# A change to a kernel

A Trainium2 kernel in Tile for eight cores. Each change is traced through the code before it is run; then its result is given, and at the end why.

## The inputs

From the reference program:

~~~python
D_MODEL = 1024
BATCH = 1
SEQ = 1024
DEPTH = 1
DEC_BATCH = 1
DEC_SEQ = 512
PAST_LEN = 128
A_HEADS = 8
A_HEAD_DIM = 128
A_WIDTH = A_HEADS * A_HEAD_DIM
B_WIDTH = D_MODEL
CONV_WIDTH = 3
CHUNK = 64
EPS = 1e-6
F_MIN = 1e-20
SPLIT_WIDTHS = (A_WIDTH, A_WIDTH, A_WIDTH, A_WIDTH, A_WIDTH, B_WIDTH, B_WIDTH, B_WIDTH, B_WIDTH, D_MODEL, D_MODEL)
PROJ_WIDTH = sum(SPLIT_WIDTHS)
SPLIT_POINTS = tuple(sum(SPLIT_WIDTHS[:j + 1]) for j in range(len(SPLIT_WIDTHS) - 1))
kernel_name = "hgrn2_shortconv_gated_hybrid_encoder"
_drawn_inputs = setup_float32
def setup_float32(seed: int = 0) -> dict:
    key = jax.random.key(0)
    ks = jax.random.split(key, 14)
    f32 = jnp.float32
    nrm = jax.random.normal
    return {
        "x_prompt": nrm(ks[0], (BATCH, SEQ, D_MODEL), f32),
        "x_sample": nrm(ks[1], (DEC_BATCH, DEC_SEQ, D_MODEL), f32),
        "norm_g": 1.0 + 0.05 * nrm(ks[2], (DEPTH, D_MODEL), f32),
        "w_in": nrm(ks[3], (DEPTH, D_MODEL, PROJ_WIDTH), f32) * (D_MODEL ** -0.5),
        "lb_fwd": 1.0 + 0.1 * nrm(ks[4], (DEPTH, A_WIDTH), f32),
        "lb_bwd": 1.0 + 0.1 * nrm(ks[5], (DEPTH, A_WIDTH), f32),
        "hnorm_g": 1.0 + 0.05 * nrm(ks[6], (DEPTH, A_WIDTH), f32),
        "conv_w": nrm(ks[7], (DEPTH, CONV_WIDTH, B_WIDTH), f32) * (CONV_WIDTH ** -0.5),
        "conv_b": 0.02 * nrm(ks[8], (DEPTH, B_WIDTH), f32),
        "w_a": nrm(ks[9], (DEPTH, A_WIDTH, D_MODEL), f32) * (A_WIDTH ** -0.5),
        "w_b": nrm(ks[10], (DEPTH, B_WIDTH, D_MODEL), f32) * (B_WIDTH ** -0.5),
        "w_o": nrm(ks[11], (DEPTH, D_MODEL, D_MODEL), f32) * (D_MODEL ** -0.5),
        "final_g": 1.0 + 0.05 * nrm(ks[12], (D_MODEL,), f32),
    }
def setup_float32(seed=0):
    import zlib
    import numpy as np
    out = dict(_drawn_inputs(seed))
    spreads = {}
    factors = {'hnorm_g': 3.718, 'conv_b': 8.0}
    for name, (base, spread) in spreads.items():
        noise = np.random.default_rng([zlib.crc32(name.encode()), seed]).standard_normal(out[name].shape)
        drawn = base * np.exp(spread * noise) if base else spread * noise
        out[name] = __import__('jax').numpy.asarray(drawn.astype(out[name].dtype))
    for name, factor in factors.items():
        out[name] = (out[name] * factor).astype(out[name].dtype)
    return out
def setup_inputs():
    return {k: jnp.asarray(v).astype(jnp.bfloat16) for k, v in setup_float32(0).items()}
~~~

## The kernel

This version passes the check below.

~~~python
from contextlib import ExitStack
import ml_dtypes
import numpy as np
import concourse.bass as bass
from concourse import mybir
BF = mybir.dt.bfloat16
F32 = mybir.dt.float32
U8 = mybir.dt.uint8
ACT = mybir.ActivationFunctionType
ALU = mybir.AluOpType
ENG = mybir.EngineType
D = 1024
KT = 8
EPS = 1e-6
F_MIN = 1e-20
LEVELS = (1, 2, 4, 8, 16, 32, 64)
ALL = [list(range(8))]
S_Q, S_FF, S_FB, S_I, S_ZA, S_CB, S_CC, S_CX, S_ZB = range(9)
def input_shard_spec():
    return {}
def _ap(t, off, dims):
    a = t[:]
    return bass.AP(a.tensor, a.offset + off, [list(a.ap[0])] + [list(d) for d in dims])
def kernel(tc, ins, outs):
    nc = tc.nc
    pid = nc.sync.partition_id()
    gpid = nc.gpsimd.partition_id()
    masks_np = np.zeros((128, 5, 128), np.uint8)
    s_i = np.arange(128)[:, None]
    t_i = np.arange(128)[None, :]
    for li, b in enumerate(LEVELS[:5]):
        masks_np[:, li, :] = ((s_i // b) ^ 1) == (t_i // b)
    masks_d = nc.inline_tensor(masks_np, name="lvl_masks")
    ident_d = nc.inline_tensor(np.eye(128, dtype=ml_dtypes.bfloat16), name="ident_c")
    pair_d = nc.inline_tensor(((s_i % 64) == (t_i % 64)).astype(np.float32), name="pair_c")
    groups = [(0, 0), (0, 512), (1, 0)]
    xin = (ins["x_prompt"], ins["x_sample"])
    with ExitStack() as es:
        cp = es.enter_context(tc.sbuf_pool(name="const", bufs=1))
        wp = es.enter_context(tc.sbuf_pool(name="work", bufs=2))
        pp = es.enter_context(tc.psum_pool(name="ps", bufs=2))
        es.enter_context(tc.manual_schedule(engines={ENG.PE, ENG.Pool, ENG.SP}))
        def scr(name):
            return wp.tile([128, 512], BF, name=name, tag="scr", bufs=7)
        def sc_tile(shape):
            return pp.tile(shape, F32, name="sc", bufs=2)
        def after(engine, tile_ap, dep_ap):
            engine.tensor_copy(tile_ap, dep_ap)
        xo_p = cp.tile([128, D], BF, name="xo_p")
        xo_s = cp.tile([64, D], BF, name="xo_s")
        for b in range(2):
            nc.sync.dma_start(out=xo_p[b * 64:(b + 1) * 64], in_=xin[0][0, bass.ds(pid * 64 + b * 512, 64), :])
        nc.sync.dma_start(out=xo_s[:], in_=xin[1][0, bass.ds(pid * 64, 64), :])
        gb = cp.tile([128, D], BF, name="gb")
        nc.scalar.dma_start(out=gb[:], in_=ins["norm_g"][0].unsqueeze(0).to_broadcast([128, D]))
        ident = cp.tile([128, 128], BF, name="ident")
        nc.scalar.dma_start(out=ident[:], in_=ident_d[:, :])
        wv = ins["w_in"][0].rearrange("(k p) (s c) -> p k s c", p=128, s=11)
        w9 = [cp.tile([128, KT, 128], BF, name=f"w9_{s}", tag=f"w9_{s}") for s in range(9)]
        def load_w9(s):
            nc.sync.dma_start(out=w9[s][:], in_=wv[:, :, s, bass.ds(pid * 128, 128)])
        ones = cp.tile([128, 128], BF, name="ones")
        neghalf = cp.tile([128, 4], F32, name="neghalf")
        warm = cp.tile([128, 4], BF, name="warm")
        nc.vector.memset(neghalf[:], -0.5)
        nc.vector.memset(ones[:], 1.0)
        nc.scalar.activation(warm[:], neghalf[:], ACT.Sigmoid)
        w_g = [cp.tile([128, KT, D], BF, name=f"w_g{h}", tag=f"big{h}") for h in range(2)]
        wgv = ins["w_in"][0].rearrange("(k p) c -> p k c", p=128)
        NE = 4
        for h in range(2):
            nc.sync.dma_start(out=w_g[0][:, h * 4:h * 4 + 4, :NE * 128], in_=wgv[:, h * 4:h * 4 + 4, 9 * D:9 * D + NE * 128])
        load_w9(S_Q)
        hme = cp.tile([128, KT, 192], BF, name="hme")
        hT = [cp.tile([128, KT, 512], BF, name=f"hT{g}", tag=f"hT{g}") for g in range(3)]
        own = ((xo_p, 128, 0), (xo_s, 64, 128))
        xn = [wp.tile([128, D], BF, name="xn_p", tag="y1p", bufs=1), wp.tile([128, D], BF, name="xn_s", tag="y1s", bufs=1)]
        for j, (xo, n, off) in enumerate(own):
            ss = wp.tile([128, 1], F32, name="ss", bufs=2)
            junk = wp.tile([128, D], BF, name="junk", bufs=1)
            nc.scalar.activation(junk[:n], xo[:n], ACT.Square, accum_out=ss[:n])
            nc.vector.tensor_tensor(xn[j][:n], xo[:n], gb[:n], ALU.mult)
            ms = wp.tile([128, 1], F32, name="ms", bufs=2)
            nc.vector.tensor_scalar(ms[:n], ss[:n], 1.0 / D, EPS, ALU.mult, ALU.add)
            rs = wp.tile([128, 1], F32, name="rs", bufs=2)
            nc.gpsimd.tensor_tensor(rs[:n], ms[:n], neghalf[:n, 0:1], ALU.pow)
            nc.vector.tensor_scalar(xn[j][:n], xn[j][:n], rs[:n], None, ALU.mult)
            tp = pp.tile([128, KT, n], BF, name="tp", bufs=1) if j == 0 else pp.tile([128, KT, n], BF, name="sc", bufs=2)
            for k in range(KT):
                nc.tensor.transpose(tp[:, k, :], xn[j][:n, k * 128:(k + 1) * 128], ident[:n, :n])
            nc.vector.tensor_copy(hme[:, 0:4, off:off + n], tp[:, 0:4, :])
            nc.scalar.activation(hme[:, 4:8, off:off + n], tp[:, 4:8, :], ACT.Copy)
        after(nc.vector, w9[S_FF][:, 0, 0:1], hme[:, 0, 0:1])
        for s in (S_FF, S_FB, S_I):
            load_w9(s)
        masks = cp.tile([128, 5, 128], U8, name="masks")
        nc.sync.dma_start(out=masks[:], in_=masks_d[:, :, :])
        gates = [cp.tile([128, 16, 128], BF, name="gt_p"), cp.tile([128, 16, 64], BF, name="gt_s")]
        NT = (128, 64)
        OFF = (0, 128)
        def pj(shape):
            return pp.tile(shape, F32, name="pj", bufs=3)
        def u_gate(j, m0, nm):
            ps = pj([128, nm, NT[j]])
            for h in range(nm):
                m = m0 + h
                for k in range(KT):
                    nc.tensor.matmul(ps[:, h, :], w_g[m // 8][:, k, (m % 8) * 128:(m % 8 + 1) * 128],
                                     hme[:, k, OFF[j]:OFF[j] + NT[j]], start=(k == 0), stop=(k == KT - 1))
            nc.scalar.activation(gates[j][:, m0:m0 + nm, :], ps[:], ACT.Sigmoid)
        with tc.collective(replica_groups=ALL, shared_outs=[h[:] for h in hT], sems=3) as cc:
            def bc(g):
                return cc.remote_dma_broadcast_einops(hT[g][:], hme[:, :, g * 64:(g + 1) * 64], remote_sem=cc.sems[g],
                                                      repeat="R p k t -> S p k (R t)")
            i0 = bc(0)
            u_gate(0, 0, 4)
            u_gate(1, 0, 4)
            hold = cp.tile([128, 4], BF, name="hold")
            nc.gpsimd.tensor_copy(hold[:, 0:1], gates[1][:, 0, 0:1])
            i1 = bc(1)
            i2 = bc(2)
            cc.wait_inc(cc.sems[0], i0, acquire=[hT[0][:]])
            cc.wait_inc(cc.sems[1], i1, acquire=[hT[1][:]])
            cc.wait_inc(cc.sems[2], i2, acquire=[hT[2][:]])
        after(nc.vector, w9[S_CX][:, 0, 0:1], hT[0][:, 0, 0:1])
        for s in (S_CX, S_CC, S_CB):
            load_w9(s)
        for h in range(2):
            nc.sync.dma_start(out=w_g[0][:, h * 4:h * 4 + 4, NE * 128:], in_=wgv[:, h * 4:h * 4 + 4, 9 * D + NE * 128:10 * D])
        hg = cp.tile([128, 1], F32, name="hg")
        cw = cp.tile([128, 3], F32, name="cw")
        cb = cp.tile([128, 1], F32, name="cb")
        nc.gpsimd.dma_start(out=cw[:], in_=ins["conv_w"][0].rearrange("t c -> c t")[bass.ds(gpid * 128, 128), :])
        nc.gpsimd.dma_start(out=cb[:], in_=ins["conv_b"][0, bass.ds(gpid * 128, 128)].rearrange("(p o) -> p o", o=1))
        nc.gpsimd.dma_start(out=hg[:], in_=ins["hnorm_g"][0, bass.ds(gpid * 128, 128)].rearrange("(p o) -> p o", o=1))
        for k in range(0, KT, 2):
            nc.sync.dma_start(out=w_g[1][:, k:k + 2], in_=wgv[:, k:k + 2, 10 * D:])
        for s in (S_ZB, S_ZA):
            load_w9(s)
        w_t = {}
        for n in ("w_b", "w_a"):
            w_t[n] = cp.tile([128, KT, D], BF, name=n)
            wd = ins[n][0].rearrange("(k p) c -> p k c", p=128)
            for k in range(0, KT, 2):
                nc.sync.dma_start(out=w_t[n][:, k:k + 2], in_=wd[:, k:k + 2])
        pair = cp.tile([128, 128], F32, name="pair")
        nc.sync.dma_start(out=pair[:], in_=pair_d[:, :])
        xs2 = cp.tile([128, 512], BF, name="xs2")
        for h in range(2):
            nc.sync.dma_start(out=xs2[h * 64:(h + 1) * 64], in_=xin[1][0, bass.ds(pid * 64, 64), h * 512:(h + 1) * 512])
        def proj(g, s):
            ps = pj([128, 512])
            for k in range(KT):
                nc.tensor.matmul(ps[:], w9[s][:, k, :], hT[g][:, k, :], start=(k == 0), stop=(k == KT - 1))
            return ps
        q_sb, Q, K, DL, v_sb, A, Ktok = {}, {}, {}, {}, {}, {}, {}
        def u_q(g):
            q_sb[g] = cp.tile([128, 512], BF, name=f"q{g}")
            nc.scalar.activation(q_sb[g][:], proj(g, S_Q)[:], ACT.Copy, scale=128.0 ** -0.5)
            Q[g] = cp.tile([128, 2, 512], BF, name=f"Q{g}")
            K[g] = cp.tile([128, 2, 512], BF, name=f"K{g}")
            DL[g] = {1: wp.tile([128, 2, 512], F32, name="D_1", bufs=2)}
        def u_f(g, s, di, ki):
            ps = proj(g, s)
            d = DL[g][1][:, di, :]
            nc.scalar.activation(d, ps[:], ACT.Sigmoid)
            nc.scalar.activation(K[g][:, ki, :], ps[:], ACT.Sigmoid, scale=-1.0)
            nc.vector.tensor_scalar(d, d, F_MIN, None, ALU.max)
            nc.vector.tensor_tensor(Q[g][:, di, :], q_sb[g][:], d, ALU.mult)
        kks = {}
        def u_kk(g):
            kks[g] = scr("kk")
            nc.vector.tensor_tensor(kks[g][:], K[g][:, 0, :], K[g][:, 1, :], ALU.add)
            d_next(g, 1)
        def u_v(g):
            u_kk(g)
            ps = pj([128, 4, 128])
            for i in range(4):
                for k in range(KT):
                    nc.tensor.matmul(ps[:, i, :], hT[g][:, k, i * 128:(i + 1) * 128], w9[S_I][:, k, :],
                                     start=(k == 0), stop=(k == KT - 1))
            v_sb[g] = cp.tile([128, 4, 128], BF, name=f"v{g}")
            nc.scalar.activation(v_sb[g][:], ps[:], ACT.Copy)
        cu = [cp.tile([128, 1026], BF, name="cu_p"), cp.tile([128, 514], BF, name="cu_s")]
        for seq, n in ((0, 1024), (1, 512)):
            nc.vector.memset(cu[seq][:, 0:1], 0.0)
            nc.vector.memset(cu[seq][:, n + 1:n + 2], 0.0)
        cx, cv = {}, {}
        ub = cp.tile([128, 8, 192], BF, name="ub")
        ua = [cp.tile([128, 8, 128], BF, name="ua_p"), cp.tile([128, 8, 64], BF, name="ua_s")]
        sza = {}
        def u_cx(g):
            cx[g] = scr("cx")
            nc.scalar.activation(cx[g][:], proj(g, S_CX)[:], ACT.Copy)
        def u_cc(g):
            seq, t0 = groups[g]
            nc.vector.tensor_tensor(cu[seq][:, 1 + t0:513 + t0], proj(g, S_CC)[:], cx[g][:], ALU.mult)
        def u_cb(g):
            seq, t0 = groups[g]
            u = cu[seq]
            t1 = wp.tile([128, 512], F32, name="cv1", bufs=1)
            nc.scalar.activation(t1[:], u[:, t0 + 1:t0 + 513], ACT.Identity, bias=cb[:], scale=cw[:, 1:2])
            nc.vector.scalar_tensor_tensor(t1[:], u[:, t0:t0 + 512], cw[:, 0:1], t1[:], ALU.mult, ALU.add)
            t3 = scr("cv3")
            nc.vector.scalar_tensor_tensor(t3[:], u[:, t0 + 2:t0 + 514], cw[:, 2:3], t1[:], ALU.mult, ALU.add)
            ps = proj(g, S_CB)
            cv[g] = scr("cv4")
            nc.vector.tensor_tensor(cv[g][:], ps[:], t3[:], ALU.mult)
        def u_zb(g):
            ps = proj(g, S_ZB)
            sg = scr("szb")
            nc.scalar.activation(sg[:], ps[:], ACT.Silu)
            r = lambda a: a.rearrange("p (a b) -> p a b", b=64)
            nc.vector.tensor_tensor(ub[:, :, g * 64:(g + 1) * 64], r(cv[g][:]), r(sg[:]), ALU.mult)
        def u_za(g):
            sza[g] = cp.tile([128, 512], BF, name=f"sza{g}")
            nc.scalar.activation(sza[g][:], proj(g, S_ZA)[:], ACT.Silu)
        def t_diag(g):
            kk = kks[g]
            sc = sc_tile([128, 4, 128])
            for c in range(4):
                sl = slice(c * 128, (c + 1) * 128)
                nc.tensor.matmul(sc[:, c, :], kk[:, sl], q_sb[g][:, sl], start=True, stop=True)
            A[g] = cp.tile([128, 4, 128], BF, name=f"A{g}")
            nc.scalar.activation(A[g][:], sc[:], ACT.Copy)
        def d_next(g, b):
            nb = 512 // b
            nxt = wp.tile([128, 2, nb // 2], F32, name=f"D_{2 * b}", bufs=2 if b < 64 else 3)
            v = DL[g][b][:].rearrange("p d (j two) -> p d j two", two=2)
            nc.vector.tensor_tensor(nxt[:], v[:, :, :, 0], v[:, :, :, 1], ALU.mult)
            DL[g][2 * b] = nxt
        def t_level(g, li):
            b = LEVELS[li]
            nb = 512 // b
            sc = sc_tile([128, 4, 128])
            for c in range(4):
                for p in range(2):
                    o = c * 128 + (1 - p) * b
                    nc.tensor.matmul(_ap(sc, o, [[2 * b, 64 // b], [1, b]]), K[g][:, p, c * 128:(c + 1) * 128],
                                     _ap(Q[g], (1 - p) * 512 + o, [[2 * b, 64 // b], [1, b]]), start=True, stop=True)
            dd = [[512 + b, 2], [2 * b, nb // 2], [1, b]]
            qm = _ap(DL[g][b], 1, [[nb - 1, 2], [2, nb // 2], [0, b]])
            km = _ap(DL[g][b], nb + 1, [[-(nb + 1), 2], [2, nb // 2], [0, b]])
            nc.vector.tensor_tensor(_ap(Q[g], 0, dd), _ap(Q[g], 0, dd), qm, ALU.mult)
            nc.gpsimd.tensor_tensor(_ap(K[g], 0, dd), _ap(K[g], 0, dd), km, ALU.mult)
            if b < 64:
                d_next(g, 2 * b)
            if b <= 16:
                nc.vector.copy_predicated(A[g][:], masks[:, li, :].unsqueeze(1).to_broadcast([128, 4, 128]), sc[:])
            else:
                for i in range(128 // b):
                    rows = slice(i * b, (i + 1) * b)
                    cols = slice((i ^ 1) * b, ((i ^ 1) + 1) * b)
                    nc.scalar.activation(A[g][rows, :, cols], sc[rows, :, cols], ACT.Copy)
        def t_ktok(g):
            kt = pp.tile([128, 8, 128], BF, name="tp", bufs=1)
            for p in range(2):
                for c in range(4):
                    nc.tensor.transpose(kt[:, p * 4 + c, :], K[g][:, p, c * 128:(c + 1) * 128], ident[:])
            Ktok[g] = wp.tile([128, 8, 128], BF, name="Ktok", bufs=2)
            nc.scalar.activation(Ktok[g][:], kt[:], ACT.Copy)
        o_ps, S = {}, {}
        def t_av(g):
            o_ps[g] = pp.tile([128, 4, 128], F32, name="o", bufs=2)
            for c in range(4):
                nc.tensor.matmul(o_ps[g][:, c, :], v_sb[g][:, c, :], A[g][:, c, :], start=(c == 0), stop=False,
                                 skip_group_check=True)
        prevS = {}
        def t_state(g, p, first, last):
            t = sc_tile([128, 4, 128])
            order = list(range(4)) if p == 0 else list(range(3, -1, -1))
            if last:
                order_kv = order[:-1]
            else:
                order_kv = order
            for c in order_kv:
                nc.tensor.matmul(t[:, c, :], Ktok[g][:, p * 4 + c, :], v_sb[g][:, c, :], start=True, stop=True)
            if first:
                prevS[p] = None
            for c in order:
                S[g, c, p] = prevS[p]
                if c not in order_kv:
                    break
                new = wp.tile([128, 128], BF, name=f"S{p}", bufs=8)
                if prevS[p] is None:
                    nc.vector.tensor_copy(new[:], t[:, c, :])
                else:
                    nc.vector.scalar_tensor_tensor(new[:], prevS[p][:], DL[g][128][:, 1 - p, c:c + 1], t[:, c, :],
                                                   ALU.mult, ALU.add)
                prevS[p] = new
        def t_inter(g):
            todo = [(c, p) for c in range(4) for p in range(2) if S[g, c, p] is not None]
            for n, (c, p) in enumerate(todo):
                nc.tensor.matmul(o_ps[g][:, c, :], S[g, c, p][:], Q[g][:, 1 - p, c * 128:(c + 1) * 128], start=False,
                                 stop=(n == len(todo) - 1), skip_group_check=True)
        ot, dg = {}, {}
        def t_o1(g):
            o = o_ps[g]
            sq = scr("sq")
            nc.scalar.activation(sq[:], o[:].rearrange("p a b -> p (a b)"), ACT.Square)
            ot[g] = scr("ot")
            nc.vector.scalar_tensor_tensor(ot[g][:], o[:].rearrange("p a b -> p (a b)"), hg[:], sza[g][:], ALU.mult, ALU.mult)
            sqs[g] = sq
        sqs = {}
        def t_ssq(g):
            sq = sqs[g]
            sp = sc_tile([128, 4])
            for c in range(4):
                nc.tensor.matmul(sp[:, c:c + 1], sq[:, c * 128:(c + 1) * 128], ones[:, 0:1], start=True, stop=True)
            ms = wp.tile([128, 4], F32, name="oms")
            nc.vector.tensor_scalar(ms[:], sp[:], 1.0 / 128, EPS, ALU.mult, ALU.add)
            rs = wp.tile([128, 4], F32, name="ors")
            nc.gpsimd.tensor_tensor(rs[:], ms[:], neghalf[:], ALU.pow)
            dg[g] = scr("dg")
            nc.vector.tensor_tensor(dg[g][:].rearrange("p (a b) -> p a b", a=4), ident[:].unsqueeze(1).to_broadcast([128, 4, 128]),
                                    rs[:].unsqueeze(2).to_broadcast([128, 4, 128]), ALU.mult)
        def t_o2(g):
            rb = sc_tile([128, 512])
            nc.tensor.matmul(rb[:], ones[:], dg[g][:], start=True, stop=True)
            dst = ua[0][:, :, g * 64:(g + 1) * 64] if g < 2 else ua[1][:]
            r = lambda a: a.rearrange("p (a b) -> p a b", b=64)
            nc.vector.tensor_tensor(dst, r(ot[g][:]), r(rb[:]), ALU.mult)
        ra = [cp.tile([128, 8, 128], BF, name="ra_p", tag="w9_0"), cp.tile([128, 8, 64], BF, name="ra_s", tag="w9_1")]
        rbp = cp.tile([128, 8, 192], BF, name="rb")
        for f in (u_q, lambda g: u_f(g, S_FF, 1, 0), lambda g: u_f(g, S_FB, 0, 1), u_v):
            f(0)
        P = 2.1
        U = lambda f, g: [(P, lambda: f(g))]
        pr = lambda g: U(u_q, g) + [(P, lambda: u_f(g, S_FF, 1, 0)), (P, lambda: u_f(g, S_FB, 0, 1))] + U(u_v, g)
        cxc = lambda g: U(u_cx, g) + U(u_cc, g)
        units = (pr(1) + cxc(0) + cxc(1) + pr(2) + U(u_cb, 0) + U(u_cb, 1) + cxc(2) + U(u_cb, 2) + U(u_za, 0) + U(u_za, 1)
                 + U(u_zb, 0) + U(u_zb, 1) + U(u_zb, 2) + U(u_za, 2))
        units += [(P / 2, lambda m=m: u_gate(0, m, 2)) for m in (4, 6, 8, 10, 12, 14)]
        sec = es.enter_context(ExitStack())
        box = {}
        def enter():
            box["cc"] = sec.enter_context(tc.collective(replica_groups=ALL, shared_outs=[ra[0][:], ra[1][:], rbp[:]], sems=3))
        def send(dst, src, i):
            cc = box["cc"]
            box[i] = cc.remote_dma_broadcast_einops(dst[:], src[:], remote_sem=cc.sems[i], rearrange="R p S f -> S p R f")
        def arrive(dst, i):
            box["cc"].wait_inc(box["cc"].sems[i], box[i], acquire=[dst[:]])
        clock = [0.0]
        def fill(until):
            while units and clock[0] + units[0][0] / 2 < until:
                c, f = units.pop(0)
                f()
                clock[0] += c
        STEP = 2.25
        now = 0.0
        extra = {
            8: [lambda: t_ktok(0)], 9: [lambda: t_av(0)], 10: [lambda: t_state(0, 0, True, False)],
            16: [lambda: t_ktok(1), enter], 17: [lambda: t_av(1), lambda: t_state(1, 1, True, False)],
            18: [lambda: t_state(1, 0, False, True)], 19: [lambda: t_state(0, 1, False, True)],
            20: [lambda: t_inter(0), lambda: t_o1(0)], 21: [lambda: t_inter(1), lambda: t_o1(1), lambda: t_ssq(0)],
            22: [lambda: t_ssq(1)], 23: [lambda: t_o2(0), lambda: send(rbp, ub, 0)],
        }
        for i in range(24):
            g, l = divmod(i, 8)
            if l == 0:
                t_diag(g)
            else:
                t_level(g, l - 1)
            for f in extra.get(i, ()):
                f()
            now += STEP
            fill(now)
        w_t["w_o"] = [cp.tile([128, 4, D], BF, name=f"w_o{h}", tag=f"hT{h}") for h in range(2)]
        for h in range(2):
            after(nc.gpsimd, w_t["w_o"][h][:, 0, 0:1], ua[0][:, 0, 0:1])
        wod = ins["w_o"][0].rearrange("(k p) c -> p k c", p=128)
        for h in range(2):
            for k in range(0, 4, 2):
                nc.sync.dma_start(out=w_t["w_o"][h][:, k:k + 2], in_=wod[:, h * 4 + k:h * 4 + k + 2])
        fg = cp.tile([128, D], BF, name="fg", tag="w9_5")
        nc.sync.dma_start(out=fg[:], in_=ins["final_g"][:].unsqueeze(0).to_broadcast([128, D]))
        fgs = cp.tile([128, 512], BF, name="fgs", tag="w9_6")
        for h in range(2):
            nc.sync.dma_start(out=fgs[h * 64:(h + 1) * 64],
                              in_=ins["final_g"][h * 512:(h + 1) * 512].unsqueeze(0).to_broadcast([64, 512]))
        tb = [cp.tile([128, KT, 128], BF, name="tb_p", tag="w9_2"), cp.tile([128, KT, 64], BF, name="tb_s", tag="w9_3")]
        mg = [cp.tile([128, KT, 128], BF, name="mg_p", tag="w9_4"), cp.tile([128, KT, 64], BF, name="mg_s", tag="w9_7")]
        def u_pb(j, m0, nm):
            n = NT[j]
            ps = pj([128, nm, n])
            for h in range(nm):
                m = m0 + h
                for k in range(KT):
                    nc.tensor.matmul(ps[:, h, :], w_t["w_b"][:, k, m * 128:(m + 1) * 128], rbp[:, k, OFF[j]:OFF[j] + n],
                                     start=(k == 0), stop=(k == KT - 1))
            nc.vector.tensor_tensor(tb[j][:, m0:m0 + nm, :], ps[:], gates[j][:, 8 + m0:8 + m0 + nm, :], ALU.mult)
        def u_pa(j, m0, nm):
            n = NT[j]
            ps = pj([128, nm, n])
            for h in range(nm):
                m = m0 + h
                for k in range(KT):
                    nc.tensor.matmul(ps[:, h, :], w_t["w_a"][:, k, m * 128:(m + 1) * 128], ra[j][:, k, :],
                                     start=(k == 0), stop=(k == KT - 1))
            t = scr("mt")
            tv = _ap(t, 0, [[n, nm], [1, n]])
            nc.vector.tensor_tensor(tv, ps[:], gates[j][:, m0:m0 + nm, :], ALU.mult)
            nc.vector.tensor_tensor(mg[j][:, m0:m0 + nm, :], tv, tb[j][:, m0:m0 + nm, :], ALU.add)
        wo = lambda k, sl: w_t["w_o"][k // 4][:, k % 4, sl]
        yall = [cp.tile([128, 8, D], BF, name="yall_p", tag="big0"), cp.tile([128, 8, 512], BF, name="yall_s", tag="big1")]
        y = [cp.tile([128, D], BF, name="y_p", tag="w9_8"), cp.tile([128, 512], BF, name="y_s")]
        def more():
            if units:
                units.pop(0)[1]()
        t_ktok(2)
        more()
        t_o2(1)
        send(ra[0], ua[0], 1)
        t_av(2)
        t_state(2, 0, True, True)
        t_state(2, 1, True, True)
        more()
        more()
        t_inter(2)
        t_o1(2)
        more()
        t_ssq(2)
        more()
        more()
        u_gate(1, 4, 4)
        t_o2(2)
        while units:
            more()
        arrive(rbp, 0)
        send(ra[1], ua[1], 2)
        arrive(ra[0], 1)
        u_pb(0, 0, 4)
        u_pb(0, 4, 4)
        u_pa(0, 0, 4)
        u_pa(0, 4, 4)
        arrive(ra[1], 2)
        sec.close()
        y1 = wp.tile([128, D], F32, name="y1p", tag="y1p", bufs=1)
        ssq = wp.tile([128, 2], F32, name="ssq")
        for h in range(2):
            sl = slice(h * 512, (h + 1) * 512)
            ps = pj([128, 512])
            for k in range(KT):
                nc.tensor.matmul(ps[:], mg[0][:, k, :], wo(k, sl), start=(k == 0), stop=(k == KT - 1))
            nc.vector.tensor_tensor(y1[:, sl], ps[:], xo_p[:, sl], ALU.add)
            jk = scr("jk")
            nc.scalar.activation(jk[:], y1[:, sl], ACT.Square, accum_out=ssq[:, h:h + 1])
        st = wp.tile([128, 1], F32, name="st")
        nc.vector.tensor_tensor(st[:], ssq[:, 0:1], ssq[:, 1:2], ALU.add)
        nc.vector.tensor_scalar(st[:], st[:], 1.0 / D, EPS, ALU.mult, ALU.add)
        rs = wp.tile([128, 1], F32, name="yrs")
        nc.gpsimd.tensor_tensor(rs[:], st[:], neghalf[:, 0:1], ALU.pow)
        nc.vector.scalar_tensor_tensor(y[0][:], y1[:], rs[:], fg[:], ALU.mult, ALU.mult)
        with tc.collective(replica_groups=ALL, shared_outs=[yall[0][:], yall[1][:]], sems=2) as cc:
            i0 = cc.remote_dma_broadcast_einops(yall[0][:], y[0][:], remote_sem=cc.sems[0], repeat="R p f -> S p R f")
            u_gate(1, 8, 4)
            u_gate(1, 12, 4)
            u_pb(1, 0, 4)
            u_pb(1, 4, 4)
            u_pa(1, 0, 4)
            u_pa(1, 4, 4)
            ps = pj([128, 512])
            for k in range(KT):
                for h in range(2):
                    nc.tensor.matmul(ps[h * 64:(h + 1) * 64], mg[1][:, k, :], wo(k, slice(h * 512, (h + 1) * 512)),
                                     start=(k == 0), stop=(k == KT - 1))
            y1s = wp.tile([128, 512], F32, name="y1s", tag="y1s", bufs=1)
            nc.vector.tensor_tensor(y1s[:], ps[:], xs2[:], ALU.add)
            ssq = wp.tile([128, 1], F32, name="ssqs")
            jk = scr("jk")
            nc.scalar.activation(jk[:], y1s[:], ACT.Square, accum_out=ssq[:])
            sp = sc_tile([128, 1])
            nc.tensor.matmul(sp[:], pair[:], ssq[:], start=True, stop=True)
            st = wp.tile([128, 1], F32, name="sts")
            nc.vector.tensor_scalar(st[:], sp[:], 1.0 / D, EPS, ALU.mult, ALU.add)
            rs = wp.tile([128, 1], F32, name="yrss")
            nc.gpsimd.tensor_tensor(rs[:], st[:], neghalf[:, 0:1], ALU.pow)
            nc.vector.scalar_tensor_tensor(y[1][:], y1s[:], rs[:], fgs[:], ALU.mult, ALU.mult)
            i1 = cc.remote_dma_broadcast_einops(yall[1][:], y[1][:], remote_sem=cc.sems[1], repeat="R p f -> S p R f")
            cc.wait_inc(cc.sems[0], i0, acquire=[yall[0][:]])
            for b in range(2):
                nc.sync.dma_start(out=outs[0][0, b * 512:(b + 1) * 512].rearrange("(r p) f -> p r f", p=64),
                                  in_=yall[0][b * 64:(b + 1) * 64])
            cc.wait_inc(cc.sems[1], i1, acquire=[yall[1][:]])
            for h in range(2):
                nc.sync.dma_start(out=outs[1][0, :, h * 512:(h + 1) * 512].rearrange("(r p) f -> p r f", p=64),
                                  in_=yall[1][h * 64:(h + 1) * 64])
~~~

## The check

Each version is built for the chip and then run in the instruction-level simulator with its race detector on. The run must end, and the outputs must be finite and agree with the reference within bounds. A version can fail by a data race, a semaphore race, a deadlock, NaN or inf, wrong values, a read of memory that it has not written, or a refusal by the build. The simulator fills memory that was never written with NaN and refuses most reads of bytes that still belong to an earlier tile. Tile gives a tile its slot at its first write; tiles of one tag take their slots in the order in which the code first writes them, while other ready work may be reordered; a deadlock over slots is found when the kernel is built.

## Change 1, to the kernel above

~~~diff
--- before.py
+++ after.py
@@ -330,7 +330,7 @@
         cxc = lambda g: U(u_cx, g) + U(u_cc, g)
         units = (pr(1) + cxc(0) + cxc(1) + pr(2) + U(u_cb, 0) + U(u_cb, 1) + cxc(2) + U(u_cb, 2) + U(u_za, 0) + U(u_za, 1)
                  + U(u_zb, 0) + U(u_zb, 1) + U(u_zb, 2) + U(u_za, 2))
-        units += [(P / 2, lambda m=m: u_gate(0, m, 2)) for m in (4, 6, 8, 10, 12, 14)]
+        late = [(P / 2, lambda m=m: u_gate(0, m, 2)) for m in (4, 6, 8, 10, 12, 14)]
         sec = es.enter_context(ExitStack())
         box = {}
         def enter():
@@ -352,8 +352,8 @@
             8: [lambda: t_ktok(0)], 9: [lambda: t_av(0)], 10: [lambda: t_state(0, 0, True, False)],
             16: [lambda: t_ktok(1), enter], 17: [lambda: t_av(1), lambda: t_state(1, 1, True, False)],
             18: [lambda: t_state(1, 0, False, True)], 19: [lambda: t_state(0, 1, False, True)],
-            20: [lambda: t_inter(0), lambda: t_o1(0)], 21: [lambda: t_inter(1), lambda: t_o1(1), lambda: t_ssq(0)],
-            22: [lambda: t_ssq(1)], 23: [lambda: t_o2(0), lambda: send(rbp, ub, 0)],
+            21: [lambda: t_inter(0), lambda: t_o1(0)], 22: [lambda: t_inter(1), lambda: t_o1(1), lambda: t_ssq(0)],
+            23: [lambda: t_ssq(1), lambda: send(rbp, ub, 0)],
         }
         for i in range(24):
             g, l = divmod(i, 8)
@@ -404,18 +404,19 @@
         wo = lambda k, sl: w_t["w_o"][k // 4][:, k % 4, sl]
         yall = [cp.tile([128, 8, D], BF, name="yall_p", tag="big0"), cp.tile([128, 8, 512], BF, name="yall_s", tag="big1")]
         y = [cp.tile([128, D], BF, name="y_p", tag="w9_8"), cp.tile([128, 512], BF, name="y_s")]
+        units += late
         def more():
-            if units:
-                units.pop(0)[1]()
+            units.pop(0)[1]()
         t_ktok(2)
         more()
+        t_o2(0)
         t_o2(1)
         send(ra[0], ua[0], 1)
-        t_av(2)
         t_state(2, 0, True, True)
         t_state(2, 1, True, True)
         more()
         more()
+        t_av(2)
         t_inter(2)
         t_o1(2)
         more()
@@ -424,8 +425,6 @@
         more()
         u_gate(1, 4, 4)
         t_o2(2)
-        while units:
-            more()
         arrive(rbp, 0)
         send(ra[1], ua[1], 2)
         arrive(ra[0], 1)
~~~

### Trace

**Step 1. The hunks.**
- Hunk 1: the six `u_gate(0, m, 2)` closures go to `late` instead of `units`. Touches "pj" PSUM order, `gates[0]`, `w_g`.
- Hunk 2: `t_inter(0)`/`t_o1(0)` move from 20 to 21; `t_inter(1)`/`t_o1(1)`/`t_ssq(0)` from 21 to 22; `t_ssq(1)` from 22 to 23. `t_o2(0)` leaves the loop; `send(rbp, ub, 0)` stays at 23. Touches tags "scr", "sc", "o", and `ua[0]`.
- Hunk 3: `units += late`; `more()` loses its guard; `t_o2(0)` is placed before `t_o2(1)`; `t_av(2)` moves behind both `t_state(2, ...)`.
- Hunk 4: `while units: more()` is removed.

**Step 2. Does the unguarded `units.pop(0)` run on an empty list, or leave gates unrun?**
`units` now holds 4+2+2+4+2+2+1+2+3+1 = 23 entries of cost 2.1. Entry n is issued in trip i once 2.1n + 1.05 < 2.25(i+1). Entry 0 goes at i=0; entry 11 (`u_v(2)`, 24.15) at i=10; entry 22 (47.25) at i=20 or 21, depending on rounding. All 23 are gone by 54, so `units` is empty after the loop and `late` adds 6. The `more()` calls are 1 after `t_ktok(2)`, 2 after the states, 1 after `t_o1(2)` and 2 after `t_ssq(2)`, which makes 6. The pops match exactly, so removing the drain loop loses nothing. The gates for m=4..14 are all written before `u_pb(0, ...)` and `u_pa(0, ...)` read `gates[0]`.

**Step 3. Are the operands of the moved loop calls ready?**
`t_o1(0)` needs `sza[0]`, entry 17 (36.75), issued at i=16; `sza[1]`, entry 18, comes at i=17. `send(rbp, ub, 0)` needs `u_zb(2)`, entry 21 (45.15), at i=20. `enter` opens the collective at 16. `S[0, c, 1]` is filled by `t_state(0, 1, ...)` at 19, before `t_inter(0)` at 21. `sqs[0]` is set at 21 and read by `t_ssq(0)` at 22; `sqs[1]` is set at 22 and read at 23. Python names and data all exist in time.

**Step 4. Can tag "scr" (7 slots) or "o" (2 slots) block?**
The new "scr" order near the end is szb0 (13, i=18), szb1 (14), szb2 (15, i=20), sq0 (16), ot0 (17), sq1 (18), ot1 (19), dg0 (20), dg1 (21), sq2 (22), ot2 (23), dg2 (24). Even in strict rotation, dg1 needs szb1, read in `u_zb(1)`; sq2 needs szb2; ot2 needs sq0, read in `t_ssq(0)`; dg2 needs ot0, read in `t_o2(0)`, which stands before `t_ssq(2)`. Each releasing reader stands earlier. For "o", `t_av(2)` is the third tile and needs `o_ps[0]` freed; its last readers are in `t_o1(0)` at 21. No cycle comes from slots.

**Step 5. Does moving `t_av(2)` break the accumulation group?**
The page on PSUM says that `first_mm` clears the bits of the whole bank in the quadrants written. `t_av(2)` starts `o_ps[2]` with `start=(c == 0)`, and `t_inter(2)` still follows it with `start=False`. `t_state(2, ...)` writes "sc" tiles, which are other banks, and reads `Ktok[2]`, written by `t_ktok(2)` above. The third "Ktok" tile needs a free slot: `Ktok[0]` is last read by `t_state(0, 1, ...)` at 19, `Ktok[1]` by `t_state(1, 0, ...)` at 18. The group stays intact.

**Step 6. Who reads `ua[0]` between the old and the new place of `t_o2(0)`?**
`ua[0]` is written only by `dst = ua[0][:, :, g * 64:(g + 1) * 64] if g < 2`, that is, by `t_o2(0)` (columns 0..63) and `t_o2(1)` (columns 64..127). Directly after the loop, and before `t_ktok(2)`, stands unchanged code:
`after(nc.gpsimd, w_t["w_o"][h][:, 0, 0:1], ua[0][:, 0, 0:1])`.
`after` is `engine.tensor_copy(tile_ap, dep_ap)`, a real read of element [:, 0, 0] of `ua[0]`. Formerly trip 23 issued `t_o2(0)` first, so column 0 was written and the copy waited for it.

Now trip 23 issues `t_level(2, 6)`, `t_ssq(1)` and the send. Then both GpSimd copies (h=0 and h=1) are traced, then the `w_o`, `fg` and `fgs` loads, `t_ktok(2)`, one gate, and only then `t_o2(0)`.

**Step 7. Does anything else write those bytes, or reorder the copy behind `t_o2(0)`?**
"ua_p" is its own name in `cp` with no shared tag, and no memset touches it. Dependencies are tracked from access history: at the copy, `ua[0]` has no writer, so no read-after-write edge exists. `t_o2(0)` comes later as a writer and receives a write-after-read edge on the copy, so the order is fixed the wrong way. Pool is also under `manual_schedule`, in code order. On every schedule the copy meets `ua[0]` with no write before it; as a slot is given at the first write, the tile does not even hold one yet.

Could this be harmless, as the copied value is overwritten by the `w_o` DMA into `w_t["w_o"][h][:, k:k + 2]`? The value would indeed never reach a result, but the read itself is one that the check names. How the builder words a read of a tile with no slot is not shown: it may be refused there, or seen in the simulator as never-written memory.

**Step 8. Remaining places.**
`send(ra[0], ua[0], 1)` follows both `t_o2(0)` and `t_o2(1)`, so its source is complete. The `rbp` send on sem 0 reads a finished `ub`, and `arrive(rbp, 0)` still stands before `u_pb`. `dg[0]` and `ot[0]` exist before the new `t_o2(0)`. The order of sends stays 0, 1, 2 with separate semaphores.

**Step 9. Weighing.**
The counts, slots, banks and semaphores close. What does not close is the pair of GpSimd copies reading `ua[0][:, 0, 0:1]` before its first writer, certain on every schedule because no edge can put the later write in front. The likely report is a read of unwritten memory. A smaller possibility is that the slotless tile shows up as a build-time deadlock, with the copy wanting a slot and the writer waiting on the copy; or as NaN on the way. The forecast is failure by the unwritten read.

Verdict before the run: it reads memory that it has not written, or goes out of bounds (chance of passing: 3 in 100).

### Result

The version read memory that it had not written, or went out of bounds.

~~~text
concourse.bass_interp.WorkerFailure: Worker process crashed during simulation: 1 (exit code 1), 2 (exit code 1), 4 (exit code 1), 5 (exit code 1), 6 (exit code 1), 8 (exit code 1)
Worker 1 raised RuntimeError: Attempt to read data for sbuf tensor ua_p_311 (id: 52) accessed memory that's uninitialized
(The other workers' errors are in this exception's `raised`, and on stderr.)
~~~

## Trying a fix

Steps 6 and 7 found this fault: `ua_p` in the message is `ua[0]`, read by the two GpSimd copies before `t_o2(0)` writes it. The repair needs a source already written there; `dg[0]`, the input of `t_o2(0)`, keeps the `w_o` loads late and `t_o2(0)` moved.

~~~diff
--- before.py
+++ after.py
@@ -368,5 +368,5 @@
         w_t["w_o"] = [cp.tile([128, 4, D], BF, name=f"w_o{h}", tag=f"hT{h}") for h in range(2)]
         for h in range(2):
-            after(nc.gpsimd, w_t["w_o"][h][:, 0, 0:1], ua[0][:, 0, 0:1])
+            after(nc.gpsimd, w_t["w_o"][h][:, 0, 0:1], dg[0][:, 0:1])
         wod = ins["w_o"][0].rearrange("(k p) c -> p k c", p=128)
         for h in range(2):
~~~

`t_ssq(0)` writes all of `dg[0]` in trip 22, and `t_o2(0)` still needs that tile, so its slot is live at both copies. The copied value is overwritten by the `w_o` loads. The copies add readers to a "scr" slot, but they wait on nothing later in the code. The chief risk is a second fault in the moved calls that the first one hid; the six pops and the slot orders recount correctly, so passing is likely. Chance of passing: 91 in 100.

The patched version passed the check.

The pass confirms that both copies now read written bytes, and that the moved calls raise no second fault in the check; it was not run on a chip. The patch cures the fault for the check. Against the kernel before change 1 one edge is gone, and the change itself had already lost it: the `w_o` loads wait for `t_ssq(0)`, no longer for `t_o2(0)`. `dg[0]` is not "the input of `t_o2(0)`" but one of its inputs: `ot[0]` and `ones` are read too.

## Why change 1 failed

The deciding rule, that a read of never-written memory is refused, is the checker's. Before the change, the two GpSimd copies were protected by trip 23, which issued `t_o2(0)` ahead of them, so they had a write to wait for. By the code, a chip's result would be unharmed (not run): the copied element is overwritten when the `w_o` load fills `w_t["w_o"][h][:, k:k + 2]` at k = 0.

On a chip. Only the checker objects to this; by the code and the pages no harm to the result on a chip follows (not run).

The trace in hindsight. The forecast was right. Steps 6 and 7 decided it, and they hold: one asked who reads `ua[0]` between the old and new places of `t_o2(0)`, the other closed the escape by another writer or a reordering. The recount agrees: 23 entries in `units`, six `more()` calls for six `late` gates, entry 22 at exactly 47.25, and "scr" tile 24, dg2, in strict rotation reusing the slot of tile 17, ot0.

The result settles step 7's doubt and step 9's smaller possibilities: the program was built, so there was neither a refusal nor a slot deadlock, and the report is uninitialized memory rather than NaN. The pass of the patched version agrees with the trace that the counts, slots and accumulation group close.

To carry over. When a producer is moved later, look for every reader of its buffer between the old and the new place, including dummy copies such as `after(...)` that exist only to order loads and whose lines the diff leaves unchanged.
